# A change to a kernel

A Trainium2 kernel in Tile. Each change is traced through the code before it is run; then its result is given, and at the end why.

## The inputs

From the reference program:

~~~python
D_MODEL = 2048
BATCH = 1
SEQ = 512
DEPTH = 1
SGU_WIDTH = D_MODEL // 2
SGU_CHUNK = 128
SGU_GROUPS = 8
SGU_GROUP_DIM = SGU_WIDTH // SGU_GROUPS
HY_WIDTH = D_MODEL // 2
HY_ORDER = 2
HY_SHORT = 3
HY_EMB = 33
HY_BANDS = (HY_EMB - 1) // 2
HY_FILTER_HIDDEN = 64
HY_DIRS = 2
HY_DECAY_TARGET = 1e-2
HY_FAST_DECAY = 0.3
HY_SLOW_DECAY = 1.5
HY_FILTER_INIT_SCALE = 0.05
N_BRANCHES = 2
D_FF = 4 * D_MODEL
IN_WIDTH = 2 * SGU_WIDTH + (HY_ORDER + 1) * HY_WIDTH + N_BRANCHES * D_MODEL
N_MOD = 6
DEEPNORM_ALPHA = (2.0 * DEPTH) ** 0.25
DEEPNORM_BETA = (8.0 * DEPTH) ** -0.25
LN_EPS = 1e-5
kernel_name = "hybrid_gmlp_hyena_deepnorm_adaln_block"
~~~

The reference program's inputs, by name, type and shape:

~~~text
x: float32 [1, 512, 2048]
c: float32 [1, 2048]
w_ada: float32 [1, 2048, 12288]
b_ada: float32 [1, 12288]
w_in: float32 [1, 2048, 9216]
b_in: float32 [1, 9216]
sgu_ln_g: float32 [1, 1024]
sgu_ln_b: float32 [1, 1024]
sgu_w: float32 [1, 8, 128, 128]
sgu_b: float32 [1, 8, 128]
hy_conv_w: float32 [1, 3, 3072]
hy_conv_b: float32 [1, 3072]
hy_w1: float32 [1, 33, 64]
hy_b1: float32 [1, 64]
hy_w2: float32 [1, 64, 64]
hy_b2: float32 [1, 64]
hy_freq: float32 [1, 64]
hy_w3: float32 [1, 64, 4096]
hy_skip: float32 [1, 2, 1024]
w_branch_a: float32 [1, 1024, 2048]
w_branch_b: float32 [1, 1024, 2048]
w_o: float32 [1, 2048, 2048]
b_o: float32 [1, 2048]
ln1_g: float32 [1, 2048]
ln1_b: float32 [1, 2048]
w_m1: float32 [1, 2048, 8192]
b_m1: float32 [1, 8192]
w_m2: float32 [1, 8192, 2048]
b_m2: float32 [1, 2048]
ln2_g: float32 [1, 2048]
ln2_b: float32 [1, 2048]
~~~

## The kernel

This version passes the check below. Parts that the changes do not touch are left out, as marked.

~~~python
import math
from contextlib import ExitStack
import numpy as np
import concourse.bass as bass
import concourse.tile as tile
from concourse import mybir
from concourse._compat import with_exitstack
from concourse.masks import make_identity
F32 = mybir.dt.float32
F32R = mybir.dt.float32r
AF = mybir.ActivationFunctionType
OP = mybir.AluOpType
PSUM = bass.MemoryType.PSUM
DRAM = bass.MemoryType.DRAM
P = 128
D = 2048
L = 512
KC = D // P
W = 1024
FF = 8192
SLAB = 8
NSLAB = FF // (SLAB * P)
# ... lines 23 to 25 left out
ALPHA = 2.0 ** 0.25
N2 = 2 * L
TWO_PI = 2.0 * math.pi
C1 = 6.28125
C2 = float(np.float32(np.round((TWO_PI - C1) * 2.0 ** 21) / 2.0 ** 21))
C3 = float(np.float32(TWO_PI - C1 - C2))
MAGIC = 1.5 * 2.0 ** 23
@with_exitstack
def block_kernel(ctx: ExitStack, tc: tile.TileContext, t):
    nc = tc.nc
    const = ctx.enter_context(tc.tile_pool(name="const", bufs=1))
    heap = ctx.enter_context(tc.tile_pool(name="heap", bufs=39))
    actp = ctx.enter_context(tc.tile_pool(name="actp", bufs=KC))
    wts = ctx.enter_context(tc.tile_pool(name="wts", bufs=3))
    small = ctx.enter_context(tc.tile_pool(name="small", bufs=2))
    dram = ctx.enter_context(tc.tile_pool(name="dram", bufs=1, space=DRAM))
    psum = ctx.enter_context(tc.tile_pool(name="psum", bufs=8, space=PSUM))
    ALL = slice(0, L)
    HALVES = slice(0, L // 2), slice(L // 2, L)
    def slot(name, dt=F32):
        return heap.tile([P, 512], dt, name=name, tag="slot")
    def slot_pair(name):
        return slot(name + "h", F32R), slot(name + "l", F32R)
    def act_pair(kc):
        both = actp.tile([P, 1024], F32R, name=f"act{kc}", tag="act")
        return both[:, 0:512], both[:, 512:1024]
    def bank(name):
        return psum.tile([P, 512], F32, name=name, tag="bank")
    def f32(ap):
        return ap.bitcast(F32)
    def load(dst, src):
        nc.sync.dma_start(dst, src)
        return dst
    def split(src, hi, lo):
        nc.scalar.copy(hi, src)
        nc.vector.tensor_tensor(lo, src, f32(hi), op=OP.subtract)
    def blocks():
        w_in, w_o, w1, w2 = t["w_in"], t["w_o"], t["w_m1"], t["w_m2"]
        for kp in range(8):
            for cg in (4, 5):
                yield w_in, cg, kp
        def groups():
            for cg in (6, 7, 8, 9, 14):
                yield w_in, cg
            for cg in range(4):
                if cg < 3:
                    yield w_in, 15 + cg
                yield t["w_b"], cg
            for cg in (2, 3, 10, 0, 1):
                yield w_in, cg
            for cg in range(4):
                yield t["w_a"], cg
                if cg < 3:
                    yield w_in, 11 + cg
            for cg in (0, 1, 2, 3, 2, 3):
# ... lines 81 to 87 stand in the diff
        for w, cg in groups():
            for kp in range(w.shape[1]):
                yield w, cg, kp
    class Weights:
        def __init__(self):
            self.blocks = blocks()
            self.raw, self.ready, self.kept, self.used = [], [], {}, set()
            self.ahead, self.done = 1, False
        def load(self):
            w, cg, kp = next(self.blocks, (None, 0, 0))
            if w is None:
                self.done = True
                return
            raw = wts.tile([P, 1024], F32, name="wraw", tag="wraw")
# ... lines 102 to 114 stand in the diff
                self.ready.append((hi, lo, what))
                self.load()
# ... lines 117 to 165 stand in the diff
                background.pop(0)()
            yield
    def dense(*args, **kw):
        out = []
        for _ in dense_steps(out, *args, **kw):
            pass
        return out
    def rstd_of(var):
        ve, sd, y, q, r = (small.tile(list(var.shape), F32, name=f"rs{k}", tag=f"rs{k}") for k in range(5))
        nc.vector.tensor_scalar(ve, var, 0.0, LN_EPS, op0=OP.max, op1=OP.add)
        nc.scalar.activation(sd, ve, AF.Sqrt)
        nc.vector.reciprocal(y, sd)
        nc.vector.tensor_mul(q, y, y)
        nc.vector.tensor_mul(q, q, ve)
        nc.vector.tensor_scalar(q, q, -0.5, 1.5, op0=OP.mult, op1=OP.add)
        nc.vector.tensor_mul(r, y, q)
        return r
    def cload(name, shape):
        return load(const.tile(list(shape), F32, name="c_" + name), t[name])
    hw1 = cload("hw1", (EMB, HID))
    featT = load(slot("featT")[:EMB], t["featT"])
    hcol = cload("hcol", (HID, 3))
    hw2 = cload("hw2", (HID, HID))
    bada = cload("bada", (P, 6, KC))
    cond = const.tile([P, D], F32, name="cond")
    for h in range(4):
        c_ = slice(512 * h, 512 * (h + 1))
        load(cond[:, c_], t["c"][:, c_].broadcast_to([P, 512]))
    ident = const.tile([P, P], F32, name="ident")
# ... lines 195 to 202 stand in the diff
        def __init__(self, order, room=lambda: 0):
            self.order, self.raw, self.room = [(m, kc, h) for m, kc in order for h in range(2)], [], room
        def load(self):
            early = sum(r[0] for r in self.raw)
            more = early < min(self.room(), 8)
            if self.order and (more or len(self.raw) - early < 3):
                m, kc, h = self.order.pop(0)
                if more:
                    raw = actp.tile([P, 1024], F32, name="araw", tag="act")
                else:
                    raw = wts.tile([P, 1024], F32, name="araw", tag="araw")
                load(raw, t["ada"][m, kc, h])
                self.raw.append((more, raw, m, kc, h))
        def step(self):
            _, raw, m, kc, h = self.raw.pop(0)
            nc.vector.scalar_tensor_tensor(raw, raw, 1.0, cond[:, 1024 * h:1024 * (h + 1)], op0=OP.mult,
                                           op1=OP.mult, accum_out=dots[:, m, kc, h:h + 1])
            if len(self.raw) < 8:
                self.load()
    def mod_sum(m, kc):
# ... lines 223 to 228 stand in the diff
        def __init__(self, w, x, hid, out):
            self.out = out[:HID]
            ps = bank("flt")
            nc.tensor.matmul(ps[:HID], w, x, start=True, stop=True)
            nc.scalar.activation(self.out, ps[:HID], AF.Identity, bias=hfb[:, hid:hid + 1], scale=hcol[:, 2:3])
        def finish(self):
            s, k = self.out, slot("sine_k")[:HID]
            nc.vector.tensor_scalar(k, s, 1.0 / TWO_PI, MAGIC, op0=OP.mult, op1=OP.add)
            nc.vector.tensor_scalar(k, k, -MAGIC, None, op0=OP.add)
            for c in (C1, C2, C3):
                nc.vector.scalar_tensor_tensor(s, k, -c, s, op0=OP.mult, op1=OP.add)
            nc.vector.tensor_scalar(s, s, math.pi, -math.pi, op0=OP.min, op1=OP.max)
            nc.scalar.activation(s, s, AF.Sin)
            return s
    def table(name, tiles):
        out = [load(slot(name), t[name][i]) for i in range(tiles)]
        def columns(k):
            return out[k // 4][:, k % 4 * P:(k % 4 + 1) * P]
        return columns
    class Forward:
        def __init__(self, src, cs):
            self.src, self.cs = src, cs
        def minus(self, out, a, b):
            if self.cs:
                nc.vector.scalar_tensor_tensor(out, a, -1.0, b, op0=OP.mult, op1=OP.add)
            else:
                nc.vector.tensor_tensor(out, a, b, op=OP.subtract)
        def even(self):
            ee = bank("f_ee")
            nc.tensor.matmul(ee, fc(4 * self.cs), self.src[0], start=True, stop=True)
            self.e0, self.ea = slot("bf_e0"), slot("bf_ea")
            nc.scalar.copy(self.e0, ee)
            self.eo = bank("f_eo")
            nc.tensor.matmul(self.eo, fc(4 * self.cs + 1), self.src[2], start=True, stop=True)
        def odd(self):
            self.o = []
            for cols in ((2, 3), (6, 8)) if self.cs == 0 else ((6, 7), (2, 9)):
                o = bank("f_o")
                for i, k in enumerate(cols):
                    nc.tensor.matmul(o, fc(k), self.src[2 * i + 1], start=(i == 0), stop=(i == 1))
                self.o.append(o)
        def sums(self, tiles):
            nc.vector.tensor_tensor(self.ea, self.e0, self.eo, op=OP.add)
            self.minus(self.e0, self.e0, self.eo)
            for half, e in enumerate((self.ea, self.e0)):
                o = self.o[half]
                nc.vector.tensor_tensor(tiles[half], e, o, op=OP.add)
                self.minus(tiles[2 + half], e, o)
    PARTS = [(o, hf, cs) for o, hf in ((1, 1), (1, 0), (0, 0), (0, 1)) for cs in range(2)]
    class Filters:
        def __init__(self):
            self.one = Sine(hw1, featT, 0, slot("sine"))
            self.a2 = slot("sine")
            nc.gpsimd.memset(self.a2[HID:], 0.0)
            nc.gpsimd.memset(self.a2[HID:HID + 1, 0:1], 1.0)
            self.src, self.raw, self.stores, self.kept, self.win = [], [], [], {}, []
        def middle(self):
            self.two = Sine(hw2, self.one.finish(), 1, self.a2)
        def ready(self):
            self.two.finish()
            self.a2 = self.a2.rearrange("h (p k) -> h k p", k=4)
        def fetch(self, n):
            o, hf, cs = PARTS[n]
            if cs == 0:
                w = [slot("w3") for _ in range(2)]
                for d in range(2):
                    load(w[d][:HID], t["w3"][o, hf, d])
                both = slot("w3p")
                load(both[HID:HID + 1], t["skip"][o, hf:hf + 1])
                self.raw.append((w, both))
            if n in (0, 2):
                for i in (2, 3) if hf else (0, 1):
                    self.win.append(load(actp.tile([P, 1024], F32, name="win", tag="act"), t["win"][i]))
        def mixed(self, n):
            if n % 2 == 0:
                self.w, self.sum = self.raw.pop(0)
                wf, wb = (w[:HID] for w in self.w)
                nc.gpsimd.tensor_tensor(self.sum[:HID], wf, wb, op=OP.add)
                nc.gpsimd.tensor_tensor(wf, wf, wb, op=OP.subtract)
        def taps(self, n):
            hf, cs = PARTS[n][1:]
            k, w = (HID, self.w[0]) if cs else (HID + 1, self.sum)
            src = []
# ... lines 312 to 338 left out
    def first_input(kc, xt):
        mod_sum(slice(0, 2), kc)
        hi, lo = act_pair(kc)
        sc, sh = mod[:, 1, kc:kc + 1], mod[:, 0, kc:kc + 1]
        nc.scalar.activation(hi, xt, AF.Identity, bias=sh, scale=sc)
        nc.scalar.activation(xt, xt, AF.Identity, bias=sh, scale=sc)
        nc.gpsimd.tensor_tensor(lo, xt, f32(hi), op=OP.subtract)
# ... lines 346 to 362 left out
    for s_, c_ in zip(silu, quarters):
        nc.scalar.activation(s_, c_, AF.Sigmoid)
    ada = Modulation(((m, kc) for kc in range(KC) for m in range(2)), lambda: KC - 2 - len(h1) - (4 if flt.win else 0))
    for _ in range(3):
# ... lines 367 to 369 left out
    for s_, c_ in zip(silu, quarters):
        nc.vector.tensor_tensor(c_, c_, s_, op=OP.mult)
# ... lines 372 to 380 left out
        for _ in range(4):
# ... lines 382 to 385 left out
    for _ in range(5):
# ... lines 387 to 390 left out
    for n in range(8):
# ... lines 392 to 399 left out
        sums = flt.transform(n)
# ... lines 401 to 411 left out
    weights.ahead = 2
# ... lines 413 to 415 left out
    for kp in range(8):
# ... lines 417 to 433 left out
        ps = bank("tr")
# ... lines 435 to 439 left out
    class Conv:
        def __init__(self, o, hf):
            self.o, self.hf, self.u, self.c, self.s, self.k = o, hf, [], [], [], []
# ... lines 443 to 465 left out
        def times(self, i):
            ck, sk = self.k[i]
            c_, s_, x = self.c[i], self.s[i], slot("prod")
# ... lines 469 to 474 left out
        def fold(self, part):
            def both(a, b):
# ... lines 477 to 496 left out
        ps = bank("inv")
        for cs in range(2):
            nc.tensor.matmul(ps, ic(4 * cs + COLUMN[cl]), y[cl][cs], start=(cs == 0), stop=(cs == 1))
        nc.vector.tensor_tensor(gate, ps, gate, op=OP.mult)
# ... lines 501 to 504 left out
        ps = bank("inv2")
# ... lines 506 to 514 left out
    def do(f, *args):
        return lambda: f(*args)
# ... lines 517 to 523 left out
    def between(conv):
# ... lines 525 to 532 left out
    def merged(*parts):
        out = {}
        for p_ in parts:
            for k, v in p_.items():
                out.setdefault(k, []).extend(v)
        return out
# ... lines 539 to 542 left out
    def last(conv):
# ... lines 544 to 552 left out
    def gate(branch, cg, stages=None):
        ps = dense(t["w_in"], 10 + 4 * branch + cg, 8, h1, stages=stages)
# ... lines 555 to 562 left out
    for _ in range(3):
# ... lines 564 to 566 left out
    for cg in range(4):
# ... lines 568 to 570 left out
        ps = dense(t["w_b"], cg, 4, Bp)
        for i in range(4):
            nc.vector.tensor_tensor(sg[i], sg[i], ps[i], op=OP.mult)
            mix.append(sg[i])
    zv = [[None, None] for _ in range(4)]
    mv = const.tile([P, 4, 2], F32, name="mv")
    st = const.tile([P, 4, 2, 6], F32, name="st")
    for hf in range(2):
        bb = load(slot("bvb"), t["b_v"][hf:hf + 1].broadcast_to([P, 512]))
        ps = dense(t["w_in"], 2 + hf, 8, h1, by_token=True)
        for i in range(4):
            zv[i][hf] = slot(f"zv{i}{hf}")
            nc.vector.tensor_tensor(zv[i][hf], ps[i], bb, op=OP.add)
        for i in range(4):
            nc.scalar.activation(zv[i][hf], zv[i][hf], AF.Gelu)
        for i in range(4):
            nc.vector.bn_stats(st[:, i, hf], zv[i][hf])
    def normed():
        for i in range(4):
            nc.vector.bn_aggr(mv[:, i], st[:, i])
        return rstd_of(mv[:, :, 1])
    def norm_rows(hf):
        return [load(slot("sln"), t[n][hf:hf + 1].broadcast_to([P, 512])) for n in ("sgu_g", "sgu_lb")]
    def norm(hf, i):
        (lg, lb), z = ln_rows[hf], zv[i][hf]
        nc.vector.tensor_scalar(z, z, mv[:, i, 0:1], rv[:, i:i + 1], op0=OP.subtract, op1=OP.mult)
        nc.vector.tensor_tensor(z, z, lg, op=OP.mult)
        nc.vector.tensor_tensor(z, z, lb, op=OP.add)
    def rows(hf):
        sgu_rows[hf] = load(slot("sw"), t["sgu_w"][hf]), load(slot("sb"), t["sgu_b"][hf:hf + 1].broadcast_to([P, 512]))
    def spatial(hf, k, out):
        sw, sb = sgu_rows[hf]
        s = slice(k * P, (k + 1) * P)
        ps = bank("mix")
        for i in range(4):
            nc.tensor.matmul(ps[:, i * P:(i + 1) * P], zv[i][hf][:, s], sw[:, s], start=True, stop=True)
        m_ = slot("mixed")
        nc.vector.tensor_tensor(m_.rearrange("c (n q) -> c n q", n=4), ps.rearrange("c (n q) -> c n q", n=4),
                                sb[:, None, s].to_broadcast([P, 4, P]), op=OP.add)
        out.append(m_)
    Ap = []
    mixed = [], []
    sgu_rows = [None, None]
    rv = normed()
    ln_rows = [norm_rows(hf) for hf in range(2)]
    stages = {1 + i: [do(norm, 0, i)] for i in range(4)}
    stages.update({5: [do(norm, 1, 0)], 6: [do(norm, 1, 1), do(rows, 0)], 7: [do(norm, 1, 2), do(norm, 1, 3)]})
    sg = gate(0, 0, stages)
    for hf in range(2):
        stages = {k: [do(spatial, k // 3, i, mixed[k // 3]) for i in (2 * (k % 3) - 2, 2 * (k % 3) - 1)]
                  for k in (1, 2, 4, 5)} if hf == 0 else {}
        if hf == 0:
            stages[3] = [do(rows, 1)]
        ps = dense(t["w_in"], hf, 8, h1, stages=stages)
        for i in range(4):
            u, n = slot("u"), 4 * hf + i
            nc.scalar.activation(u, ps[i], AF.Gelu, bias=bin_c[:, n:n + 1], scale=1.0)
            nc.vector.tensor_tensor(mixed[hf][i], mixed[hf][i], u, op=OP.mult)
        for u in mixed[hf]:
            Ap.append(slot_pair("A"))
            split(u, *Ap[-1])
    mp = []
    def parts(kc):
        hi, lo = act_pair(kc)
        split(mix[kc], hi, lo)
        mp.append((hi, lo))
    for cg in range(4):
        if cg:
            sg = gate(0, cg)
        ps = dense(t["w_a"], cg, 4, Ap,
                   stages={k: [do(parts, 3 * k + j) for j in range(3)] for k in range(4)} if cg == 3 else None)
        for i in range(4):
            m_ = mix[4 * cg + i]
            nc.vector.tensor_tensor(sg[i], sg[i], ps[i], op=OP.mult)
            nc.vector.tensor_tensor(m_, m_, sg[i], op=OP.add)
    assert not background
    for m in (2, 4, 3, 5):
# ... lines 648 to 828 stand in the diff
        f = []
        if s:
# ... lines 831 to 868 stand in the diff
        return math.pi * (((2 * k[None, :] + 1) * (4 * p + cl)[:, None]) % (2 * N2)) / N2
    cols = [fn(angles(cl)) for fn in (np.cos, np.sin) for cl in (0, 2, 1, 3)]
    fwd = np.zeros((3, 128, 512), np.float32)
    inv = np.zeros((2, 128, 512), np.float32)
    for i, m in enumerate(cols + [-cols[7], -cols[3]]):
        fwd[i // 4, :, i % 4 * 128:(i % 4 + 1) * 128] = m
        if i < 8:
            inv[i // 4, :, i % 4 * 128:(i % 4 + 1) * 128] = m.T / L
    return fwd, inv
def _features():
    f = np.float32
    tt = np.linspace(0.0, 1.0, L).astype(f)[:, None]
    omega = f(2.0 * math.pi) * np.arange(L, dtype=f)[:, None] / f(L)
    bands = np.linspace(1e-4, (EMB - 1) // 2 - 1, (EMB - 1) // 2).astype(f)[None, :]
    arg = (bands * omega).astype(f)
    feats = np.concatenate([tt, np.cos(arg), -np.sin(arg)], axis=-1).astype(f)
    lo, hi = math.log(1e-2) / 1.5, math.log(1e-2) / 0.3
    deltas = np.abs(np.linspace(lo, hi, W)).astype(f)[None, :]
    win = np.exp((-tt * deltas).astype(f)).astype(f)
    return np.ascontiguousarray(feats.T), win
def _blocks(w, pairs_last=True):
    k, n = w.shape
    a = w.reshape(k // 256, 2, 128, n // 512, 512).transpose(3, 0, 2, 1, 4)
    return np.ascontiguousarray(a).reshape(n // 512, k // 256, 128, 1024)
def _layout(x, c, w_ada, b_ada, w_in, b_in, sgu_ln_g, sgu_ln_b, sgu_w, sgu_b,
            hy_conv_w, hy_conv_b, hy_w1, hy_b1, hy_w2, hy_b2, hy_freq, hy_w3, hy_skip,
            w_branch_a, w_branch_b, w_o, b_o, ln1_g, ln1_b,
            w_m1, b_m1, w_m2, b_m2, ln2_g, ln2_b):
    con = np.ascontiguousarray
    col = lambda v: con(v.reshape(-1, 128).T)
    feats, win = _features()
    fwd, inv = _transforms()
    a = {}
    a["c"] = con(c)
    a["featT"], a["fwd"], a["inv"] = feats, fwd, inv
    a["win"] = con(win.reshape(128, 2, 2, 2, 512).transpose(3, 1, 0, 2, 4)).reshape(4, 128, 1024)
    a["hw1"], a["hw2"] = con(hy_w1[0]), con(hy_w2[0])
    a["hcol"] = con(np.stack([hy_b1[0], hy_b2[0], hy_freq[0]], axis=1))
    a["w3"] = con(hy_w3[0].reshape(HID, 2, 2, 2, 512).transpose(2, 3, 1, 0, 4))
    a["skip"] = con(hy_skip[0].reshape(2, 2, 512))
    a["xT"] = con(x[0].T).reshape(KC, 128, L)
    a["ada"] = con(w_ada[0].T.reshape(6, KC, 128, 2, 1024).transpose(0, 1, 3, 2, 4))
    a["bada"] = con(b_ada[0].reshape(6, KC, 128).transpose(2, 0, 1))
    a["w_in"] = _blocks(w_in[0])
    a["bin"] = col(b_in[0])
    a["b_v"] = con(b_in[0][W:2 * W]).reshape(2, 512)
    cw = np.concatenate([hy_conv_w[0], hy_conv_b[0][None]], axis=0)
    a["hcw"] = con(cw.reshape(4, 24, 128).transpose(2, 1, 0))
    a["sgu_g"], a["sgu_lb"] = con(sgu_ln_g[0]).reshape(2, 512), con(sgu_ln_b[0]).reshape(2, 512)
# ... lines 918 to 925 stand in the diff
    return a
def kernel(**inputs):
    import concourse.bacc as _bacc
    from concourse.bass_utils import run_bass_kernel_spmd as _run
    arrays = _layout(**{k: np.asarray(v) for k, v in inputs.items()})
    nc = _bacc.Bacc("TRN2", target_bir_lowering=False, num_devices=1)
    t, feed = {}, {}
# ... lines 933 to 941 stand in the diff
~~~

## The check

Each version is built for the chip and then run in the instruction-level simulator with its race detector on. The run must end, and the outputs must be finite and agree with the reference within bounds. A version can fail by a data race, a semaphore race, a deadlock, NaN or inf, wrong values, a read of memory that it has not written, or a refusal by the build. The simulator fills memory that was never written with NaN and refuses most reads of bytes that still belong to an earlier tile. Tile gives a tile its slot at its first write; tiles of one tag take their slots in the order in which the code first writes them, while other ready work may be reordered; a deadlock over slots is found when the kernel is built.

## Change 1, to the kernel above

~~~diff
--- before.py
+++ after.py
@@ -81,7 +81,7 @@
                 yield w_o, cg
             for s in range(NSLAB):
                 n = SLAB // 4
-                for cg in range(n) if s else (0, 1, 0, 1):
+                for cg in range(n) if s else (0, 0, 1):
                     yield w1, s * n + cg
                 for cg in (0, 1, 2, 3):
                     yield w2, s * 4 + cg
@@ -102,13 +102,20 @@
             load(raw, w[cg, kp])
             self.raw.append((raw, (w.name, cg, kp)))
         def tiles(self, what):
-            if what[0] == t["w_m2"].name and what[1] >= NSLAB * 4 - 2:
+            if self.keeps(what):
                 both = [actp.tile([P, 1024], F32R, name="wkeep", tag="act") for _ in range(2)]
                 self.kept[what] = both
                 return both
             return [wts.tile([P, 1024], F32R, name=n, tag=n) for n in ("whi", "wlo")]
+        def keeps(self, what):
+            return what[0] == t["w_m2"].name and what[1] >= NSLAB * 4 - 2
         def prepare(self):
-            while self.raw and len(self.ready) <= self.ahead:
+            for _ in range(4):
+                if not self.raw:
+                    return
+                ring = sum(not self.keeps(r[2]) for r in self.ready)
+                if ring > self.ahead and not self.keeps(self.raw[0][1]):
+                    return
                 raw, what = self.raw.pop(0)
                 hi, lo = self.tiles(what)
                 split(raw, hi, lo)
@@ -117,49 +124,34 @@
         def take(self, w, cg, kp):
             if (w.name, cg, kp) in self.used:
                 return self.kept[w.name, cg, kp]
-            self.prepare()
+            if not self.done or self.raw:
+                self.prepare()
             hi, lo, what = self.ready.pop(0)
             self.used.update(k for k in self.kept if k == what)
             assert what == (w.name, cg, kp), (what, w.name, cg, kp)
             return hi, lo
     weights = Weights()
     background = []
-    def dense_steps(out, w, cg, pairs, act, tok=ALL, by_token=False, stages=None, tail=None):
+    def dense_steps(out, w, cg, pairs, act, tok=ALL, by_token=False, stages=None):
         n = tok.stop - tok.start
         full = [bank(f"d{i}") for i in range(4)]
         out.extend(b[:, :n] for b in full)
-        def products(i, kp, hi, lo):
+        for kp in range(pairs):
+            hi, lo = weights.take(w, cg, kp)
             for j in range(2):
                 kc = 2 * kp + j
                 ah, al = act[kc]
                 first, last = kc == 0, kc == 2 * pairs - 1
-                if by_token:
-                    s = slice(i * P, (i + 1) * P)
-                    c = slice(512 * j, 512 * (j + 1))
-                    terms = (ah[:, s], hi[:, c]), (ah[:, s], lo[:, c]), (al[:, s], hi[:, c])
-                else:
-                    s = slice(512 * j + i * P, 512 * j + (i + 1) * P)
-                    terms = (hi[:, s], ah[:, tok]), (hi[:, s], al[:, tok]), (lo[:, s], ah[:, tok])
-                for m, (a, b) in enumerate(terms):
-                    nc.tensor.matmul(out[i], a, b, start=first and m == 0, stop=last and m == 2)
-                if not tail or kp < pairs - 2:
-                    yield
-        kept = []
-        for kp in range(pairs):
-            hi, lo = weights.take(w, cg, kp)
-            if tail and kp >= pairs - 2:
-                kept.append((kp, hi, lo))
-                if len(kept) == 2:
-                    for i in range(4):
-                        for k_ in kept:
-                            for _ in products(i, *k_):
-                                pass
-                        tail(i, out[i])
-            else:
-                live = [products(i, kp, hi, lo) for i in range(4)]
-                for _ in range(2):
-                    for g in live:
-                        next(g)
+                for i in range(4):
+                    if by_token:
+                        s = slice(i * P, (i + 1) * P)
+                        c = slice(512 * j, 512 * (j + 1))
+                        terms = (ah[:, s], hi[:, c]), (ah[:, s], lo[:, c]), (al[:, s], hi[:, c])
+                    else:
+                        s = slice(512 * j + i * P, 512 * j + (i + 1) * P)
+                        terms = (hi[:, s], ah[:, tok]), (hi[:, s], al[:, tok]), (lo[:, s], ah[:, tok])
+                    for m, (a, b) in enumerate(terms):
+                        nc.tensor.matmul(out[i], a, b, start=first and m == 0, stop=last and m == 2)
             for f in (stages or {}).get(kp, ()):
                 f()
             if background:
@@ -195,8 +187,6 @@
     make_identity(nc, ident)
     inv_d = const.tile([P, 1], F32, name="inv_d")
     nc.vector.memset(inv_d, 1.0 / D)
-    mean4 = const.tile([P, P], F32, name="mean4")
-    nc.vector.memset(mean4, 1.0 / 512.0)
     dots = const.tile([P, 6, KC, 2], F32, name="dots")
     mod = const.tile([P, 6, KC], F32, name="mod")
     class Modulation:
@@ -223,6 +213,7 @@
         nc.vector.tensor_tensor(mod[:, m, kc], dots[:, m, kc, 0], dots[:, m, kc, 1], op=OP.add)
         nc.vector.tensor_tensor(mod[:, m, kc], mod[:, m, kc], bada[:, m, kc], op=OP.add)
     spec = dram.tile([2, 2, 4, 2, P, 512], F32, name="spec")
+    grow = dram.tile([2, D], F32, name="grow")
     hfb = const.tile([HID, 2], F32, name="hfb")
     nc.vector.tensor_scalar(hfb, hcol[:, 0:2], hcol[:, 2:3], None, op0=OP.mult)
     class Sine:
@@ -648,181 +639,154 @@
         mod_sum(m, slice(0, KC))
     for kc in range(12, KC):
         parts(kc)
-    class Norm:
-        def __init__(self):
-            self.s, self.s2, self.shift = slot("ln_s"), slot("ln_s2"), slot("ln_k")
-            self.rs, self.mr = slot("ln_r"), slot("ln_m")
-            self.rest = []
-        def first(self, chunks):
-            tot = slot("ln_t")
-            nc.vector.tensor_tensor(tot, chunks[0], chunks[1], op=OP.add)
-            for c_ in chunks[2:]:
-                nc.vector.tensor_tensor(tot, tot, c_, op=OP.add)
-            ps = bank("ln_shift")
-            nc.tensor.matmul(ps, mean4, tot, start=True, stop=True)
-            nc.scalar.copy(self.shift, ps)
-        def shifted(self, c_, eng=nc.vector):
-            eng.tensor_tensor(c_, c_, self.shift, op=OP.subtract)
-        def add(self, chunks, fresh=False, tok=ALL):
-            s, s2 = self.s[:, tok], self.s2[:, tok]
-            sq = []
-            for c_ in chunks:
-                sq.append(s2 if fresh and not sq else slot("ln_sq")[:, tok])
-                nc.scalar.activation(sq[-1], c_, AF.Square)
-            for i, c_ in enumerate(chunks):
-                if fresh and i == 0:
-                    nc.gpsimd.tensor_copy(s, c_)
-                else:
-                    nc.gpsimd.tensor_tensor(s, s, c_, op=OP.add)
-                    nc.vector.tensor_tensor(s2, s2, sq[i], op=OP.add)
-        def add_one(self, c_, tok):
-            sq = slot("ln_sq")[:, tok]
-            nc.scalar.activation(sq, c_, AF.Square)
-            nc.gpsimd.tensor_tensor(self.s[:, tok], self.s[:, tok], c_, op=OP.add)
-            self.catch_up(tok)
-            self.rest.append(sq)
-        def catch_up(self, tok):
-            for sq in self.rest:
-                nc.vector.tensor_tensor(self.s2[:, tok], self.s2[:, tok], sq, op=OP.add)
-            self.rest = []
-        def sums(self, tok):
-            ps = bank("ln_ps")
-            for k, acc in enumerate((self.s, self.s2)):
-                for i in range(2):
-                    c0 = tok.start + i * P
-                    nc.tensor.matmul(ps[:, 2 * k + i:2 * k + i + 1], acc[:, c0:c0 + P], inv_d, start=True, stop=True)
-            v, m = (small.tile([P, 2], F32, name=f"ln_{k}", tag=f"ln_{k}") for k in "vm")
-            nc.vector.tensor_copy(m, ps[:, 0:2])
-            nc.vector.tensor_mul(v, m, m)
-            nc.vector.tensor_tensor(v, ps[:, 2:4], v, op=OP.subtract)
-            r = rstd_of(v)
-            nc.vector.scalar_tensor_tensor(m, m, -1.0, r, op0=OP.mult, op1=OP.mult)
-            self.cols = r, m
-        def spread(self, tok):
-            ps = bank("ln_b")
-            for k, src in enumerate(self.cols):
-                for i in range(2):
-                    c0 = (2 * k + i) * P
-                    nc.tensor.matmul(ps[:, c0:c0 + P], src[:, i:i + 1].to_broadcast([P, P]), ident,
-                                     start=True, stop=True)
-            nc.scalar.copy(self.rs[:, tok], ps[:, 0:256])
-            nc.scalar.copy(self.mr[:, tok], ps[:, 256:512])
-        def scale(self, x, tok):
-            nc.vector.tensor_tensor(x, x, self.rs[:, tok], op=OP.mult)
-        def move(self, x, tok, eng):
-            eng.tensor_tensor(x, x, self.mr[:, tok], op=OP.add)
     warm = small.tile([P, 1], F32, name="warm", tag="warm")
     nc.scalar.activation(warm, inv_d, AF.Sqrt)
-    cols = cload("cols", (P, 6, KC))
+    cols = cload("cols", (P, 2, KC))
     bm1 = cload("bm1", (P, FF // P))
-    b_o, ln1_g, ln1_b, b_m2, ln2_g, ln2_b = (cols[:, i] for i in range(6))
-    lnc = const.tile([P, 5, KC], F32, name="lnc")
-    gbo, a2, s2, ag, ab = (lnc[:, i] for i in range(5))
-    g1, sc2, sh2, g2 = mod[:, 2], mod[:, 4], mod[:, 3], mod[:, 5]
-    nc.vector.tensor_mul(gbo, g1, b_o)
+    ln1_g, ln1_b = (cols[:, i] for i in range(2))
+    lnc = const.tile([P, 2, KC], F32, name="lnc")
+    a2, s2 = (lnc[:, i] for i in range(2))
+    sc2, sh2 = mod[:, 4], mod[:, 3]
     nc.vector.tensor_mul(a2, ln1_g, sc2)
     nc.vector.tensor_mul(s2, ln1_b, sc2)
     nc.vector.tensor_tensor(s2, s2, sh2, op=OP.add)
-    nc.vector.tensor_scalar(ag, ln1_g, ALPHA, None, op0=OP.mult)
-    nc.vector.tensor_mul(ab, g2, b_m2)
-    nc.vector.scalar_tensor_tensor(ab, ln1_b, ALPHA, ab, op0=OP.mult, op1=OP.add)
-    r1 = []
-    ln1 = Norm()
-    def residual_load(cg):
-        r1.extend(load(slot("xr"), t["xT"][n]) for n in range(4 * cg, 4 * cg + 4))
-    def residual(n):
-        nc.scalar.activation(r1[n], r1[n], AF.Identity, bias=gbo[:, n:n + 1], scale=ALPHA)
-    def gated(ps, gate_, n, tok):
-        x = r1[n][:, tok]
-        nc.vector.scalar_tensor_tensor(x, ps, gate_[:, n:n + 1], x, op0=OP.mult, op1=OP.add)
-        return x
-    def add_to(ln, ps, gate_, cg, count, tok=ALL):
-        xs = [gated(ps[i], gate_, 4 * cg + i, tok) for i in range(4)]
-        if count:
-            ln.add(xs, tok=tok)
-    def add_late(ln, gate_, cg, tok):
-        def late(i, ps):
-            ln.add_one(gated(ps, gate_, 4 * cg + i, tok), tok)
-            if i == 3:
-                ln.catch_up(tok)
-        return late
-    def first_group(ln):
-        ln.first(r1[:4])
-        for x in r1[:4]:
-            ln.shifted(x)
-        ln.add(r1[:4], True)
+    TILES = range(4)
+    COLS = [slice(512 * c, 512 * (c + 1)) for c in range(4)]
+    def gate_rows():
+        both = small.tile([P, 2, KC], F32, name="gcols", tag="gcols")
+        nc.scalar.copy(both[:, 0], mod[:, 2])
+        nc.scalar.copy(both[:, 1], mod[:, 5])
+        ps = bank("gT")
+        nc.tensor.transpose(ps[:2 * KC, :P], both.rearrange("p g k -> p (g k)"), ident)
+        rows_ = slot("gT")
+        nc.scalar.copy(rows_[:2 * KC, :P], ps[:2 * KC, :P])
+        for i in range(2):
+            nc.sync.dma_start(grow[i].rearrange("(k p) -> k p", p=P), rows_[i * KC:(i + 1) * KC, :P])
+    def row(src, name="row"):
+        return load(slot(name), src.broadcast_to([P, 512]))
+    gate_rows()
+    g1_row = [wts.tile([P, 1024], F32, name="g1row", tag="araw") for _ in range(2)]
+    for i, g in enumerate(g1_row):
+        load(g, grow[0:1, 1024 * i:1024 * (i + 1)].broadcast_to([P, 1024]))
+    load(cond, grow[1:2].broadcast_to([P, D]))
+    g1_row = [g1_row[c // 2][:, c % 2 * 512:(c % 2 + 1) * 512] for c in range(4)]
+    g2_row = [cond[:, s] for s in COLS]
+    r = [[None] * 4 for _ in TILES]
+    st1 = const.tile([P, 4, 4, 6], F32, name="st1")
+    st2 = const.tile([P, 4, 4, 6], F32, name="st2")
+    def residual(c):
+        gb = row(t["rows"][0:1, COLS[c]])
+        nc.gpsimd.tensor_scalar(gb, gb, 1.0 / ALPHA, None, op0=OP.mult)
+        nc.gpsimd.tensor_tensor(gb, gb, g1_row[c], op=OP.mult)
+        for i in TILES:
+            r[i][c] = load(slot("r"), t["x"][i][:, COLS[c]])
+            nc.gpsimd.tensor_tensor(r[i][c], r[i][c], gb, op=OP.add)
+    def token_dense(w, cg, pairs, act, tiles=TILES, stages=None):
+        out = {i: bank("t") for i in tiles}
+        for kp in range(pairs):
+            hi, lo = weights.take(w, cg, kp)
+            for j in range(2):
+                kc = 2 * kp + j
+                ah, al = act[kc]
+                c = slice(512 * j, 512 * (j + 1))
+                for i in tiles:
+                    s = slice(i * P, (i + 1) * P)
+                    for m, (a, b) in enumerate(((ah[:, s], hi[:, c]), (ah[:, s], lo[:, c]), (al[:, s], hi[:, c]))):
+                        nc.tensor.matmul(out[i], a, b, start=kc == 0 and m == 0, stop=kc == 2 * pairs - 1 and m == 2)
+            for f in (stages or {}).get(kp, ()):
+                f()
+        return out
+    def gated_1(ps, c, tiles=TILES):
+        for i in tiles:
+            x = slot("gated")
+            nc.vector.tensor_tensor(x, ps[i], g1_row[c], op=OP.mult)
+            nc.vector.scalar_tensor_tensor(r[i][c], r[i][c], ALPHA, x, op0=OP.mult, op1=OP.add)
+            nc.vector.bn_stats(st1[:, i, c], r[i][c])
+    def gated_2(ps, c, tiles=TILES, stats=False):
+        for i in tiles:
+            x = slot("gated")
+            nc.vector.tensor_tensor(x, ps[i], g2_row[c], op=OP.mult)
+            nc.vector.tensor_tensor(r[i][c], r[i][c], x, op=OP.add)
+            if stats:
+                nc.vector.bn_stats(st2[:, i, c], r[i][c])
+    def moments(st, tiles):
+        m = small.tile([P, len(tiles), 2], F32, name="moments", tag="moments")
+        for k, i in enumerate(tiles):
+            nc.vector.bn_aggr(m[:, k], st[:, i])
+        return m[:, :, 0], rstd_of(m[:, :, 1])
     h2 = []
-    def normal_1(k, tok):
-        ln1.scale(r1[k][:, tok], tok)
-        ln1.move(r1[k][:, tok], tok, nc.gpsimd)
-    def second_input(k, tok, between=None):
-        if k == len(h2):
-            h2.append(act_pair(k))
-        x = r1[k][:, tok]
-        hi, lo = (h[:, tok] for h in h2[k])
-        h = slot("h2")[:, tok]
-        nc.gpsimd.tensor_scalar(h, x, a2[:, k:k + 1], s2[:, k:k + 1], op0=OP.mult, op1=OP.add)
-        nc.scalar.activation(hi, x, AF.Identity, bias=s2[:, k:k + 1], scale=a2[:, k:k + 1])
-        if between is not None:
-            normal_1(between, tok)
-        nc.vector.tensor_tensor(lo, h, f32(hi), op=OP.subtract)
-    def normal_both(k, tok):
-        if k < 2:
-            normal_1(k, tok)
-        else:
-            second_input(k - 2, tok, k if k < KC else None)
-    def spread_over(step, tok, first, k0=0, k1=KC, n=2):
-        return {first + i // n: [do(step, k0 + j, tok) for j in range(i, min(i + n, k1 - k0))]
-                for i in range(0, min(k1 - k0, n * (8 - first)), n)}
-    def prepare(cg, k):
-        return {k: [do(residual, 4 * cg + i) for i in range(4)],
-                k + 1: [do(ln1.shifted, r1[4 * cg + i]) for i in range(4)] if cg else []}
+    def normal_1(mom, tiles, c):
+        for k, i in enumerate(tiles):
+            nc.vector.tensor_scalar(r[i][c], r[i][c], mom[0][0][:, k:k + 1], mom[0][1][:, k:k + 1],
+                                    op0=OP.subtract, op1=OP.mult)
+    def turned(tiles, kc, held):
+        ps, h = bank("h2T"), slot("h2")
+        for k in range(2):
+            s = slice((kc + k) % 4 * P, ((kc + k) % 4 + 1) * P)
+            for j, i in enumerate(tiles):
+                nc.tensor.transpose(ps[:, (2 * k + j) * P:(2 * k + j + 1) * P], r[i][kc // 4][:, s], ident)
+        for k in range(2):
+            s, n = slice(256 * k, 256 * (k + 1)), kc + k
+            nc.scalar.activation(h[:, s], ps[:, s], AF.Identity, bias=s2[:, n:n + 1], scale=a2[:, n:n + 1])
+        held.append(h)
+    def second_input(tiles, kc, held):
+        tok, h = slice(tiles[0] * P, (tiles[-1] + 1) * P), held.pop(0)
+        for k in range(2):
+            if kc + k == len(h2):
+                h2.append(act_pair(kc + k))
+            hi, lo = (x[:, tok] for x in h2[kc + k])
+            split(h[:, 256 * k:256 * (k + 1)], hi, lo)
+    def skip_path(c):
+        g, b, m = (row(t["rows"][k:k + 1, COLS[c]]) for k in (1, 2, 3))
+        nc.gpsimd.tensor_tensor(m, m, g2_row[c], op=OP.mult)
+        nc.vector.scalar_tensor_tensor(b, b, ALPHA, m, op0=OP.mult, op1=OP.add)
+        for i in TILES:
+            nc.vector.scalar_tensor_tensor(r[i][c], r[i][c], ALPHA, g, op0=OP.mult, op1=OP.mult)
+            nc.vector.tensor_tensor(r[i][c], r[i][c], b, op=OP.add)
     w_o = t["w_o"]
-    residual_load(0)
-    add_to(ln1, dense(w_o, 0, 8, mp, stages=merged(prepare(0, 4), {5: [do(residual_load, 1)]})), g1, 0, False)
-    add_to(ln1, dense(w_o, 1, 8, mp, stages=merged(
-        {1: [do(first_group, ln1)]}, prepare(1, 2), {5: [do(residual_load, 2)]})), g1, 1, True)
+    early, late = (0, 1), (2, 3)
     tok_0, tok_1 = HALVES
-    for tok in HALVES:
-        for cg in (2, 3):
+    mom, held = {early: [], late: []}, []
+    def norm_stages(tiles, first):
+        out = {first: [lambda: mom[tiles].append(moments(st1, tiles)), do(normal_1, mom[tiles], tiles, 0)]}
+        for k in range(1, 4):
+            out.setdefault(first + k, []).append(do(normal_1, mom[tiles], tiles, k))
+        return out
+    residual(0)
+    gated_1(token_dense(w_o, 0, 8, mp, stages={2: [do(residual, 1)]}), 0)
+    gated_1(token_dense(w_o, 1, 8, mp, stages={2: [do(residual, 2)], 5: [do(residual, 3)]}), 1)
+    for tiles in (early, late):
+        for c in (2, 3):
             stages = {}
-            if tok is tok_0:
-                stages = prepare(cg, 2)
-                if cg == 2:
-                    stages[5] = [do(residual_load, 3)]
-            elif cg == 2:
-                stages = merged({1: [do(ln1.sums, tok_0)], 2: [do(ln1.spread, tok_0)]},
-                                spread_over(normal_1, tok_0, 3, n=4))
-            else:
-                stages = spread_over(second_input, tok_0, 1)
-            add_to(ln1, dense(w_o, cg, 8, mp, tok, stages=stages), g1, cg, True, tok)
+            if tiles is late and c == 2:
+                stages = norm_stages(early, 1)
+                for n in range(8):
+                    stages.setdefault(2 + n * 3 // 4, []).append(do(turned, early, 2 * n, held))
+            elif tiles is late:
+                stages = {1 + n: [do(second_input, early, 2 * n, held)] for n in range(7)}
+            gated_1(token_dense(w_o, c, 8, mp, tiles, stages), c, tiles)
     def hidden(ps, n0, f, tok=ALL):
         for i in range(4):
             n = n0 + i
             if len(f) <= i + n0 % SLAB:
                 f.append(slot_pair("f"))
             fh, fl = (x[:, tok] for x in f[i + n0 % SLAB])
-            r = slot("relu")[:, tok]
-            nc.scalar.activation(r, ps[i], AF.Relu, bias=bm1[:, n:n + 1], scale=1.0)
-            nc.scalar.activation(fh, r, AF.Square)
-            nc.vector.tensor_tensor(r, r, r, op=OP.mult)
-            nc.vector.tensor_tensor(fl, r, f32(fh), op=OP.subtract)
-    def skip_path(k, _):
-        nc.gpsimd.tensor_scalar(r1[k], r1[k], ag[:, k:k + 1], ab[:, k:k + 1], op0=OP.mult, op1=OP.add)
-    pairs = []
-    def normal_2(k, tok):
-        if k < KC:
-            ln2.scale(r1[k][:, tok], tok)
-        if 0 <= k - 1 < KC:
-            ln2.move(r1[k - 1][:, tok], tok, nc.vector if k % 3 == 0 else nc.gpsimd)
-        if k >= 2:
-            n = k - 2
-            if n % 2 == 0:
-                pairs.append(slot("out").rearrange("p (k t) -> p k t", k=2))
-            x = r1[n][:, tok]
-            nc.scalar.activation(pairs[-1][:, n % 2], x, AF.Identity, bias=ln2_b[:, n:n + 1], scale=ln2_g[:, n:n + 1])
-            if n % 2:
-                nc.sync.dma_start(t["out"][n // 2][:, :, tok], pairs[-1])
+            x = slot("relu")[:, tok]
+            nc.scalar.activation(x, ps[i], AF.Relu, bias=bm1[:, n:n + 1], scale=1.0)
+            nc.scalar.activation(fh, x, AF.Square)
+            nc.vector.tensor_tensor(x, x, x, op=OP.mult)
+            nc.vector.tensor_tensor(fl, x, f32(fh), op=OP.subtract)
+    def last_norm(i, spread):
+        mean, rstd = moments(st2, (i,))
+        shift = small.tile([P, 1], F32, name="shift", tag="shift")
+        nc.vector.scalar_tensor_tensor(shift, mean, -1.0, rstd, op0=OP.mult, op1=OP.mult)
+        for c in range(4):
+            x = r[i][c]
+            nc.scalar.activation(x, x, AF.Identity, bias=shift, scale=rstd)
+            nc.vector.tensor_tensor(x, x, ln2_g[c], op=OP.mult)
+            eng = nc.gpsimd if c in spread else nc.vector
+            eng.tensor_tensor(x, x, ln2_b[c], op=OP.add)
+            nc.sync.dma_start(t["out"][i][:, COLS[c]], x)
     w1, w2 = t["w_m1"], t["w_m2"]
     n1 = SLAB // 4
     for s in range(NSLAB):
@@ -831,38 +795,27 @@
             for cg in range(n1):
                 hidden(dense(w1, s * n1 + cg, 8, h2), SLAB * s + 4 * cg, f)
         else:
-            plans = [merged({0: [do(second_input, k, tok_0) for k in (14, 15)], 1: [do(ln1.sums, tok_1)],
-                             2: [do(ln1.spread, tok_1)]}, spread_over(normal_both, tok_1, 3, 0, 5, 1)),
-                     spread_over(normal_both, tok_1, 0, 5, 13, 1),
-                     spread_over(normal_both, tok_1, 0, 13, KC + 2, 1), spread_over(skip_path, None, 0)]
-            for i, stages in enumerate(plans):
-                hidden(dense(w1, i % 2, 8, h2, HALVES[i // 2], stages=stages), 4 * (i % 2), f, HALVES[i // 2])
+            stages = merged({0: [do(second_input, early, KC - 2, held)]}, norm_stages(late, 0))
+            for n in range(8):
+                stages.setdefault(2 + n * 3 // 4, []).extend([do(turned, late, 2 * n, held), do(second_input, late, 2 * n, held)])
+            hidden(dense(w1, 0, 8, h2, tok_0, stages=stages), 0, f, tok_0)
+            hidden(dense(w1, 0, 8, h2, tok_1), 0, f, tok_1)
+            hidden(dense(w1, 1, 8, h2, stages={2 * c: [do(skip_path, c)] for c in range(4)}), 4, f)
         if s < NSLAB - 1:
             for cg in range(4):
-                add_to(None, dense(w2, 4 * s + cg, SLAB // 2, f), g2, cg, False)
+                gated_2(token_dense(w2, 4 * s + cg, SLAB // 2, f), cg)
             continue
-        ln2 = Norm()
-        def part(cg, tok=ALL, stages=None):
-            if cg < 3 or tok is early:
-                add_to(ln2, dense(w2, 4 * s + cg, SLAB // 2, f, tok, stages=stages), g2, cg, cg > 0, tok)
-            else:
-                dense(w2, 4 * s + 3, SLAB // 2, f, tok, stages=stages, tail=add_late(ln2, g2, 3, tok))
-        def shift(cg, eng=nc.vector):
-            return [do(ln2.shifted, r1[n], eng) for n in range(4 * cg, 4 * cg + 4)]
-        def norm_early(a, b):
-            return [do(normal_2, k, early) for k in range(a, b)]
-        early, late = HALVES
-        part(0)
-        part(1, stages={1: [do(first_group, ln2)], 2: shift(1), 3: shift(2, nc.gpsimd)})
-        part(2, early, {0: shift(3, nc.gpsimd)})
-        part(3, early)
-        part(2, late, {0: [do(ln2.sums, early)], 1: [do(ln2.spread, early)] + norm_early(0, 3),
-                       2: norm_early(3, 7), 3: norm_early(7, 10)})
-        part(3, late, {0: norm_early(10, 14), 1: norm_early(14, KC + 2)})
-        ln2.sums(late)
-        ln2.spread(late)
-        for k in range(KC + 2):
-            normal_2(k, late)
+        gated_2(token_dense(w2, 4 * s, SLAB // 2, f), 0, stats=True)
+        ln2_g = [row(t["rows"][4:5, COLS[c]], "ln2") for c in range(4)]
+        ln2_b = [wts.tile([P, 1024], F32, name="ln2b", tag="araw") for _ in range(2)]
+        for i, g in enumerate(ln2_b):
+            load(g, t["rows"][5:6, 1024 * i:1024 * (i + 1)].broadcast_to([P, 1024]))
+        ln2_b = [ln2_b[c // 2][:, c % 2 * 512:(c % 2 + 1) * 512] for c in range(4)]
+        gated_2(token_dense(w2, 4 * s + 1, SLAB // 2, f), 1, stats=True)
+        for i in TILES:
+            for c in (2, 3):
+                gated_2(token_dense(w2, 4 * s + c, SLAB // 2, f, (i,)), c, (i,), stats=True)
+            last_norm(i, (0, 2) if i < 3 else (1,))
 def _transforms():
     k, p = np.arange(128), np.arange(128)
     def angles(cl):
@@ -918,8 +871,9 @@
     a["sgu_w"] = con(sgu_w[0].reshape(2, 4, 128, 128).transpose(0, 3, 1, 2)).reshape(2, 128, 512)
     a["sgu_b"] = con(sgu_b[0]).reshape(2, 512)
     a["w_a"], a["w_b"], a["w_o"] = _blocks(w_branch_a[0]), _blocks(w_branch_b[0]), _blocks(w_o[0])
-    vecs = np.stack([b_o[0], ln1_g[0], ln1_b[0], b_m2[0], ln2_g[0], ln2_b[0]])
-    a["cols"] = con(vecs.reshape(6, KC, 128).transpose(2, 0, 1))
+    a["cols"] = con(np.stack([ln1_g[0], ln1_b[0]]).reshape(2, KC, 128).transpose(2, 0, 1))
+    a["rows"] = con(np.stack([b_o[0], ln1_g[0], ln1_b[0], b_m2[0], ln2_g[0], ln2_b[0]]))
+    a["x"] = con(x[0]).reshape(4, 128, D)
     a["w_m1"], a["bm1"] = _blocks(w_m1[0]), col(b_m1[0])
     m2 = w_m2[0].reshape(NSLAB, SLAB // 2, 2, 128, 4, 512).transpose(0, 4, 1, 3, 2, 5)
     a["w_m2"] = con(m2).reshape(NSLAB * 4, SLAB // 2, 128, 1024)
@@ -933,9 +887,9 @@
     for name, a in arrays.items():
         feed[f"in_{name}"] = a
         t[name] = nc.dram_tensor(f"in_{name}", a.shape, mybir.dt.from_np(a.dtype), kind="ExternalInput").ap()
-    t["out"] = nc.dram_tensor("out_0", (KC // 2, 128, 2, L), F32, kind="ExternalOutput").ap()
+    t["out"] = nc.dram_tensor("out_0", (4, 128, D), F32, kind="ExternalOutput").ap()
     with tile.TileContext(nc) as tc:
         with tc.manual_schedule():
             block_kernel(tc, t)
     r = _run(nc, [feed], core_ids=[0])
-    return np.ascontiguousarray(np.asarray(r.results[0]["out_0"]).transpose(0, 2, 1, 3).reshape(D, L).T)[None]
+    return np.ascontiguousarray(np.asarray(r.results[0]["out_0"]).reshape(L, D))[None]
~~~

### Trace

1. Hunks in order.
- `groups`: slab 0 w1 order (0,1,0,1) becomes (0,0,1).
- `tiles`/`keeps`/`prepare`/`take`: kept w2 blocks no longer count toward the ring; at most 4 preparations per call.
- `dense_steps`: `tail` and the inner generator go.
- `mean4` goes; DRAM tile `grow` [2, D] is added.
- Norm and residual: `Norm` goes; token-major `r[i][c]` (16 "slot" tiles), `st1`, `st2`, `token_dense`, `turned`, `held`, and g1 rows in tag "araw" come in; `cond` is reused for g2.
- Last slab: one token tile at a time, with `last_norm`.
- Host: `rows`, `x`, a smaller `cols`, and output (4,128,D).

2. Weight order for w_o. The generator yields column groups 0,1,2,3,2,3. The consumer takes c=0, c=1, then (2,3) for early and (2,3) for late. For w1 in slab 0, `dense(w1, 0, tok_0)`, `dense(w1, 0, tok_1)`, `dense(w1, 1)` match (0,0,1). In the last slab w2 goes 28, 29, then 30, 31 for i=0. For i=1..3 the key is in `used`, so `kept` answers. The assert holds.

3. Does the new `prepare` ask for kept slots too early? Name w2 28/29 blocks B0..B7 and 30/31 blocks K0..K7. With ahead=2, take B4 finds ready B4,B5, adds B6, ring is 3, raw[0]=B7, return. Take B5 adds B7, then K0,K1,K2 (four trips). Take B6 adds K3..K6, and B7 adds K7. K0 is first written after every w1 matmul, so all 16 `h2` act slots have had their last reader emitted. Eight blocks times 2 tiles is 16, exactly bufs=KC. Ring tiles are 3 in ready against bufs=3, with the previous block's matmuls already emitted. `ready` entries are (hi, lo, what), so `r[2]` is right; raw entries carry `what` at index 1. No wait here points to later work.

4. `h2` against `mp` in the act tag. `mp` fills 16 slots. In late c=3, `second_input(early, 2n)` runs at kp=1+n. At kp=1, mp[0..3] have been read for the last time and 2 slots are asked for. At kp=7 the total is 14 asked, 16 free. Chunks 14 and 15 follow at kp=0 of the first w1 dense. `act[kc]` for kc=14 is looked up at kp=7, where `h2` has 16 entries. Closed by `{1 + n: ...}`.

5. Is anything transposed before it is normalised? `norm_stages(early, 1)` puts c0..c3 at kp 1..4. `turned` n=0..7 sits at 2,2,3,4,5,5,6,7. It needs c=n//2: n=2 (c1, ready at 2) at 3; n=4 (c2, at 3) at 5; n=6 (c3, at 4) at 6. For late, first=0, earlier still. `held` gets 8 entries, loses 7 in late c=3, and the last at stage 0 of w1 before late appends begin at stage 2. `merged` puts that pop first. Late then appends and pops in pairs, so FIFO order is correct. Early moments run after all the early `bn_stats`.

6. `tok_1` halves of `h2` are written while the tok_0 dense reads columns 0:256; columns 256:512 are disjoint. The tok_1 dense is emitted after late n=7 at stage 7. Good.

7. Heap slots, 39. Late c=2: r 16 + held 8 + a few gated. Slab 0's third dense: 16 + 8 f + 3 rows per `skip_path`. Middle slabs: 16 + 16 f + relu/gated. Last slab: 16 + 16 + 4 `ln2_g` = 36, leaving 3 for `gated`, each released after its add. At w_o start `mix` has already been split and Ap's readers emitted. No count exceeds 39.

8. Tag "araw", bufs 3: two g1 tiles, last read in late c=3; two `ln2b` tiles come in the last slab. Free. PSUM, bufs 8: 4 dense banks plus one `h2T` in flight and earlier banks whose readers are emitted. `h2T` uses 4x128 = 512 fp32 columns, one bank. Its four transposes do not accumulate, so clearing written bits hurts nothing, as the Trainium skill's PSUM page says of transposes packed in a bank.

9. `gate_rows`. `both` is [128,32], transposed to ps[:32,:128]; row i*16+k holds gate i, chunk k. `grow[i]` viewed as "(k p) -> k p" places channel 128k+p. The loads of `grow` follow the writes on the same queue, and queue order is no completion order (DMA page), but `grow` is a pool tile, so its RAW dependency is tracked and gets a semaphore. `cond`'s overwrite waits for modulation readers in the same way; `assert not background` precedes it.

10. Arithmetic. `residual`: x + b_o*g1/ALPHA; `gated_1` times ALPHA plus ps*g1 gives ALPHA*x + g1*(ps+b_o). `skip_path`: ALPHA*n*ln1_g + ALPHA*ln1_b + b_m2*g2, rows 1, 2, 3 matching the host stack. It runs in the third dense, after every `turned` late. Input for h2 uses a2, s2 on the unscaled norm. `last_norm`: x*rstd - mean*rstd, then gain and shift from rows 4, 5. All four `st2[:, i, c]` are written before it: c=0 and 1 over TILES, c=2,3 for i. The output index i*128+p is the token, and reshape(L, D) agrees.

11. Operand rules. GpSimd touches only SBUF (`gb`, `r`, `m`, `x`). VectorE ops have one PSUM input. Matmuls take F32R pairs with 512 moving columns; transposes are F32 with an F32 identity. `bias=shift, scale=rstd` are [P,1] fp32 tiles. `hidden` renames its local to `x`, so outer `r` is not shadowed; `rstd_of` has its own `r`. `bn_aggr` gets [P,4,6].

12. Space. Const loses mean4 512, cols 256, lnc 192; gains st1+st2 768. Small gains gcols 256, moments and shift about 128, loses ln_v and ln_m about 128. Net growth is about 64 bytes per partition. Listed pools are 78+64+48 = 190 KiB, cond 8, remaining constants a few KiB; the limit is about 208. The left-out constants cannot be added, but growth is trivial.

13. `dense_steps` still yields once per kp, so the left-out users keep their cadence. No removed block carried a manual wait.

14. Weighing: no fault found. The riskiest access is the write of kept weights into the act slots of `h2`, closed by `if ring > self.ahead and not self.keeps(...)` together with w2 29 standing between. Remaining doubt lies in builder acceptance of the new access patterns and in left-out lines. The forecast is a pass.

Verdict before the run: it passes the check (chance of passing: 86 in 100).

### Result

The version passed the check. It also gave the right result on a Trainium2 chip.

## Why change 1 passed

A near version deadlocked:

~~~text
DeadlockException: Deadlock detected!
Tile act0_8955 (needed by I-8956, InstActivation from kernel.py::727) is waiting for a slot of tag 'act' of pool 'actp' (bufs=16); all of that tag's slots are held by act0_7744, act10_7864, act11_7867, act12_7886, act13_7889, act14_7892, act15_7895, act1_7747, act2_7750, act3_7783, act4_7786, act5_7789, act6_7822, act7_7825, act8_7828, act9_7861.
Tile wraw_8967 (needed by I-8968, InstDMACopy from kernel.py::57) is waiting for a slot of tag 'wraw' (without tag= or offset=, a tile's tag is its name) of pool 'wts' (bufs=3); all of that tag's slots are held by wraw_8895, wraw_8915, wraw_8935.
[cut]
~~~

From that version to this one (the hunks that bear on the fault; 2 others are left out):

~~~diff
--- before.py
+++ after.py
@@ -103,11 +103,18 @@
             self.raw.append((raw, (w.name, cg, kp)))
         def tiles(self, what):
-            if what[0] == t["w_m2"].name and what[1] >= NSLAB * 4 - 2:
+            if self.keeps(what):
                 both = [actp.tile([P, 1024], F32R, name="wkeep", tag="act") for _ in range(2)]
                 self.kept[what] = both
                 return both
             return [wts.tile([P, 1024], F32R, name=n, tag=n) for n in ("whi", "wlo")]
+        def keeps(self, what):
+            return what[0] == t["w_m2"].name and what[1] >= NSLAB * 4 - 2
         def prepare(self):
-            while self.raw and len(self.ready) <= self.ahead:
+            for _ in range(4):
+                if not self.raw:
+                    return
+                ring = sum(not self.keeps(r[2]) for r in self.ready)
+                if ring > self.ahead and not self.keeps(self.raw[0][1]):
+                    return
                 raw, what = self.raw.pop(0)
                 hi, lo = self.tiles(what)
@@ -712,22 +720,21 @@
             nc.vector.tensor_scalar(r[i][c], r[i][c], mom[0][0][:, k:k + 1], mom[0][1][:, k:k + 1],
                                     op0=OP.subtract, op1=OP.mult)
-    def second_input(tiles, kc):
-        ps = bank("h2T")
+    def turned(tiles, kc, held):
+        ps, h = bank("h2T"), slot("h2")
         for k in range(2):
+            s = slice((kc + k) % 4 * P, ((kc + k) % 4 + 1) * P)
             for j, i in enumerate(tiles):
-                s = slice((kc + k) % 4 * P, ((kc + k) % 4 + 1) * P)
                 nc.tensor.transpose(ps[:, (2 * k + j) * P:(2 * k + j + 1) * P], r[i][kc // 4][:, s], ident)
-        tok = slice(tiles[0] * P, (tiles[-1] + 1) * P)
-        h = slot("h2")
+        for k in range(2):
+            s, n = slice(256 * k, 256 * (k + 1)), kc + k
+            nc.scalar.activation(h[:, s], ps[:, s], AF.Identity, bias=s2[:, n:n + 1], scale=a2[:, n:n + 1])
+        held.append(h)
+    def second_input(tiles, kc, held):
+        tok, h = slice(tiles[0] * P, (tiles[-1] + 1) * P), held.pop(0)
         for k in range(2):
             if kc + k == len(h2):
                 h2.append(act_pair(kc + k))
-            hi = h2[kc + k][0][:, tok]
-            x, hx = ps[:, 256 * k:256 * (k + 1)], h[:, 256 * k:256 * (k + 1)]
-            nc.scalar.activation(hi, x, AF.Identity, bias=s2[:, kc + k:kc + k + 1], scale=a2[:, kc + k:kc + k + 1])
-            nc.vector.tensor_scalar(hx, x, a2[:, kc + k:kc + k + 1], s2[:, kc + k:kc + k + 1], op0=OP.mult, op1=OP.add)
-        for k in range(2):
             hi, lo = (x[:, tok] for x in h2[kc + k])
-            nc.vector.tensor_tensor(lo, h[:, 256 * k:256 * (k + 1)], f32(hi), op=OP.subtract)
+            split(h[:, 256 * k:256 * (k + 1)], hi, lo)
     def skip_path(c):
         g, b, m = (row(t["rows"][k:k + 1, COLS[c]]) for k in (1, 2, 3))
@@ -752,9 +759,10 @@
         for c in (2, 3):
             stages = {}
-            if tiles is late:
-                stages = norm_stages(early, 1) if c == 2 else {}
-                ks = range(0, 6, 2) if c == 2 else range(6, KC, 2)
-                for n, kc in enumerate(ks):
-                    stages.setdefault(5 + n if c == 2 else 1 + n, []).append(do(second_input, early, kc))
+            if tiles is late and c == 2:
+                stages = norm_stages(early, 1)
+                for n in range(8):
+                    stages.setdefault(2 + n * 3 // 4, []).append(do(turned, early, 2 * n, held))
+            elif tiles is late:
+                stages = {1 + n: [do(second_input, early, 2 * n, held)] for n in range(7)}
             gated_1(token_dense(w_o, c, 8, mp, tiles, stages), c, tiles)
     def hidden(ps, n0, f, tok=ALL):
@@ -788,7 +796,7 @@
                 hidden(dense(w1, s * n1 + cg, 8, h2), SLAB * s + 4 * cg, f)
         else:
-            stages = norm_stages(late, 0)
-            for n, kc in enumerate(range(0, KC, 2)):
-                stages.setdefault(3 + n // 2, []).append(do(second_input, late, kc))
+            stages = merged({0: [do(second_input, early, KC - 2, held)]}, norm_stages(late, 0))
+            for n in range(8):
+                stages.setdefault(2 + n * 3 // 4, []).extend([do(turned, late, 2 * n, held), do(second_input, late, 2 * n, held)])
             hidden(dense(w1, 0, 8, h2, tok_0, stages=stages), 0, f, tok_0)
             hidden(dense(w1, 0, 8, h2, tok_1), 0, f, tok_1)
@@ -804,5 +812,4 @@
             load(g, t["rows"][5:6, 1024 * i:1024 * (i + 1)].broadcast_to([P, 1024]))
         ln2_b = [ln2_b[c // 2][:, c % 2 * 512:(c % 2 + 1) * 512] for c in range(4)]
-        weights.ahead = 9
         gated_2(token_dense(w2, 4 * s + 1, SLAB // 2, f), 1, stats=True)
         for i in TILES:
~~~

The easiest place to break is the first write of the `h2` pairs. `act_pair` takes tag `act`, bufs=16, and `mp` holds all 16 until late c=3 reads it for the last time. The version asks for `h2` only there: `stages = {1 + n: [do(second_input, early, 2 * n, held)] for n in range(7)}`. At kp=1, `mp[0]` to `mp[3]` have had their last matmuls and two slots are wanted; by kp=7 all 16 are released and 14 are asked for. Chunks 14 and 15 follow at stage 0 of the first w1 dense.

The near version ran `second_input` for kc 0, 2 and 4 at stages 5 to 7 of late c=2. Its message shows `act0_8955`, wanted by an InstActivation, waiting while act0 to act15 hold every slot; those are the `mp` tiles, which c=3 must still read. The `wraw` wait is likely a consequence. The cure splits the work: `turned` goes into "slot" tiles through `held`, and `act_pair` moves to c=3. The kernel before change 1 was protected by `spread_over(second_input, tok_0, 1)` in group 3. The new `keeps` test and the dropped `weights.ahead = 9` change how far the last slab's weights are prepared ahead; neither was run alone.

The trace in hindsight. Step 4 decided it, recounting the `act` slots against the last reads of `mp`; step 5 supports it with the order of `held`. Step 14 ranks the kept weights as riskier, though the near version broke at the place of step 4. One slip, without effect: step 11 says "Matmuls take F32R pairs with 512 moving columns", but the w1 products with `tok_0` and `tok_1` move 256. Step 12 rested on left-out constants and step 13 on left-out users; the pass settles the doubts about space and about builder acceptance of the new access patterns. The chip run settles the result there.

To carry over. When work that first writes a tile of a full tag is moved earlier, find the last read in code order of each tile holding that tag's slots, and check that enough of those reads precede the new write.
